# A change to a kernel

A Trainium2 kernel in raw Bass. Each change is traced through the code before it is run; then its result is given, and at the end why.

## The inputs

From the reference program:

~~~python
D_MODEL = 1024
BATCH = 1
SEQ = 1024
DEPTH = 1
MIX_WIDTH = D_MODEL
RWKV_WIDTH = MIX_WIDTH // 2
RWKV_HEAD_DIM = 64
RWKV_HEADS = RWKV_WIDTH // RWKV_HEAD_DIM
RWKV_DECAY_LORA = 64
RWKV_AAA_LORA = 64
RWKV_GATE_LORA = 128
RWKV_GN_EPS = 64e-5
GLA_WIDTH = MIX_WIDTH - RWKV_WIDTH
GLA_HEADS = 4
GLA_DV = GLA_WIDTH // GLA_HEADS
GLA_DK = GLA_DV // 2
GLA_KEY_WIDTH = GLA_HEADS * GLA_DK
GLA_GATE_LORA = 16
GLA_GATE_TEMP = 16.0
GLA_CHUNK = 64
CONV_WIDTH = 3
PLE_DIM = 256
D_FF = -(-8 * D_MODEL // (3 * 256)) * 256
NORM_EPS = 1e-6
RWKV_SPLITS = (RWKV_WIDTH, 2 * RWKV_WIDTH, 3 * RWKV_WIDTH,
               3 * RWKV_WIDTH + 2 * RWKV_DECAY_LORA,
               3 * RWKV_WIDTH + 2 * RWKV_DECAY_LORA + RWKV_AAA_LORA)
RWKV_IN_WIDTH = RWKV_SPLITS[-1] + RWKV_GATE_LORA
GLA_SPLITS = (2 * GLA_KEY_WIDTH + GLA_WIDTH, 2 * GLA_KEY_WIDTH + 2 * GLA_WIDTH)
GLA_IN_WIDTH = GLA_SPLITS[-1] + 2 * GLA_GATE_LORA
IN_WIDTH = RWKV_IN_WIDTH + GLA_IN_WIDTH
GRID_W = 64
def setup_inputs(seed=0):
    out = dict(first_inputs(seed))
    for name, value in second_inputs(seed + 1).items():
        if name != "x":
            out[name + "_2"] = value
    return out
def setup_inputs(seed=0):
    import zlib
    import numpy as np
    out = dict(_drawn_inputs(seed))
    spreads = {}
    factors = {'rwkv_ln_b': 5.857,
     'gla_a_up': 3.0,
     'ple_gate_b': 8.0,
     'ctx_2': 6.264,
     'c_ctx_2': 3.003,
     'b_ada_2': 3.407,
     'norm1_g_2': 8.0,
     'norm2_g_2': 22.074,
     'dw_bias_2': 36.919,
     'conv_ln_g_2': 51.803,
     'conv_ln_b_2': 47.371,
     'rpb_2': 25.1,
     'final_g_2': 21.769}
    for name, (base, spread) in spreads.items():
        noise = np.random.default_rng([zlib.crc32(name.encode()), seed]).standard_normal(out[name].shape)
        drawn = base * np.exp(spread * noise) if base else spread * noise
        out[name] = __import__('jax').numpy.asarray(drawn.astype(out[name].dtype))
    for name, factor in factors.items():
        out[name] = (out[name] * factor).astype(out[name].dtype)
    return out
~~~

## The kernel

This version passes the check below. Parts that the changes do not touch are left out, as marked.

~~~python
import math
from contextlib import ExitStack
import numpy as np
import concourse.bass as bass
from concourse import mybir
F32 = mybir.dt.float32
F32R = mybir.dt.float32r
ALU = mybir.AluOpType
ACTF = mybir.ActivationFunctionType
AX = mybir.AxisListType
PART = 128
TOK = 1024
HALF = 512
D = 1024
DC = D // PART
CH = 64
NBLK = TOK // PART
RW = 512
RPAIR = 4
LANES = 2 * RPAIR
LEVELS = 6
NSUB = 16
# ... lines 23 to 37 left out
def constants():
    c = {}
    f = np.float32
    c["ident"] = np.eye(PART, dtype=f)
    t = np.arange(PART)
    same = (t[:, None] // CH) == (t[None, :] // CH)
    s, q = t[:, None], t[None, :]
    c["tri"] = np.concatenate([DECAY * np.where(same, inc.astype(f) - 0.5, 0) for inc in (s <= q, s >= q)], 1).astype(f)
    tt = np.arange(CH)
    g, gm = np.zeros((2, CH, GSLOT, CH), f), np.zeros((2, CH, GLEV * CH + 1), f)
    for d in range(2):
        pos = tt if d == 0 else CH - 1 - tt
        ps, pq = pos[:, None], pos[None, :]
        for lev in range(GLEV):
            w = 2 ** lev
            mid = (pq // (2 * w)) * 2 * w + w
            g[d, :, lev + 1] = np.where(pq >= mid, (ps >= mid) & (ps <= pq), (ps > pq) & (ps < mid))
# ... lines 55 to 59 left out
    c["gsum"] = np.tile(g.transpose(1, 0, 2, 3).reshape(CH, -1), (2, 1))
    c["gla_mask"] = np.tile(gm.transpose(1, 0, 2).reshape(CH, -1), (2, 1))
    m = np.zeros((CH, 2, 2, CH), f)
    m[:, 0, 0] = tt[:, None] < tt[None, :]
    m[:, 0, 1] = tt[:, None] <= tt[None, :]
    m[:, 1, 0] = tt[:, None] > tt[None, :]
    m[:, 1, 1] = tt[:, None] >= tt[None, :]
    c["gram_mask"] = np.tile(m.reshape(CH, -1), (2, 1))
    lm = np.zeros((CH, LEVELS, 2, CH), f)
    for d in range(2):
        pos = tt if d == 0 else CH - 1 - tt
        for lev in range(LEVELS):
            w = 2 ** lev
            blk = pos // (2 * w)
# ... lines 74 to 80 stand in the diff
    c["head_sel"] = np.stack([t < CH, t >= CH], 1).astype(f)
    n = 16
    inv = (np.float32(10000.0) ** (-np.arange(n, dtype=f) / n)).astype(f)
    tok = np.arange(TOK)
    ch = np.arange(64)
    p = np.where((ch < 32)[:, None], (tok // GRID)[None, :], (tok % GRID)[None, :]).astype(f)
    ang = (p * inv[ch % n][:, None]).astype(f)
    sign = np.where((ch % 32) < 16, -1.0, 1.0).astype(f)[:, None]
    c["rope_cos"] = np.tile(np.cos(ang), (2, 1)).astype(f)
    c["rope_sin"] = np.tile(np.sin(ang) * sign, (2, 1)).astype(f)
    c["swap"] = (s == (q ^ 16)).astype(f)
    cs = np.clip(np.arange(GRID) - WIN_C // 2, 0, GRID - WIN_C)
    inside = (np.arange(GRID)[None, :] >= cs[:, None]) & (np.arange(GRID)[None, :] < cs[:, None] + WIN_C)
    c["col_mask"] = np.tile(np.where(inside, 0.0, NEG).astype(f), (2, 1))
# ... lines 95 to 98 left out
        self.sem, self.step, self.n, self.at = nc.alloc_semaphore(name), step, 0, {}
    def one(self, *name):
        self.n += 1
        if name:
            self.at[name] = self.n
        return self.sem, self.step
# ... lines 105 to 113 left out
class Engine(Count):
    def __init__(self, nc, name, eng):
        super().__init__(nc, name, 1)
        self.queue, self.e, self.seen = eng, Mute(), {}
    def wait_ge(self, *marks):
        for counter, n in marks:
            if counter.real and n > self.seen.get(counter, 0):
                self.seen[counter] = n
                self.e.wait_ge(counter.sem, n * counter.step)
# ... lines 123 to 141 left out
        self.rows, self.at, self.n = [], {}, 0
    def add(self, name, ap2d):
        self.at[name] = self.n
# ... lines 145 to 150 left out
class Kernel:
    def __init__(self, nc, ins, out):
        self.nc, self.i, self.out = nc, ins, out
        self.counters = []
        self.pe = self.engine("pe", nc.tensor)
        self.act = self.engine("act", nc.scalar)
        self.dve = self.engine("dve", nc.vector)
        self.pool = self.engine("pool", nc.gpsimd)
        self.sp = self.engine("sp", nc.sync)
        self.engines = (self.pe, self.act, self.dve, self.pool, self.sp)
        self.t_misc, self.t_h, self.t_st, self.t_in = (self.transfer(n) for n in ("t_misc", "t_h", "t_st", "t_in"))
        self.t_n, self.t_z, self.t_keep = (self.transfer(n) for n in ("t_n", "t_z", "t_keep"))
# ... lines 163 to 169 stand in the diff
        self.t_d = [self.transfer(f"t_d{n}") for n in range(2)]
        self.t_out = [self.transfer(f"t_out{n}") for n in range(2)]
        self.ps = nc.alloc_psum_tensor("ps", [PART, 8, HALF], F32)
        self.room, self.made, self.also = 0, 0, {}
        self.dram = {}
        for n, shape in (("h", (NBLK, PART, D)), ("rows", (4, D)), ("la", (NBLK, PART, 512)), ("sg", (2, NBLK + 1, PART, RW)), ("lo", (3, PART, TOK)),
                         ("nd", (2, LANES, 2, CH * CH + CH)), ("zd", (2, 8, 4, 2, 2, 16, 16)), ("v", (PART, 4, TOK)), ("y_gla", (PART, 4, TOK)),
                         ("rpb", (HEADS, RPB_R, GRID, PART))):
            self.dram[n] = nc.dram_tensor(f"{n}_dram", shape, F32, kind="Internal").ap()
    def engine(self, name, queue):
# ... lines 180 to 182 left out
    def transfer(self, name):
        t = Count(self.nc, name, 16)
        self.counters.append(t)
        return t
    def sb(self, name, shape, dt=F32):
        n = 4
        for s in shape[1:]:
            n *= s
        self.made += 1
        t = self.nc.alloc_sbuf_tensor_at(f"{name}_{self.made}", shape, dt, offset=self.base + self.room)
        self.room += -(-n // 32) * 32
        assert self.base + self.room <= self.nc.sbuf_usable_end, (name, self.room)
        return t
    def meet(self, me, name, *more):
        me.at["end", name] = me.n
        if more:
            self.also[name] = more
        me.wait_ge(*(other["end", name] for other in self.engines), *self.also.get(name, ()))
    def col(self, name, k=0, rows=PART):
        at = self.cols_at[name] + k
# ... lines 203 to 221 left out
        i, sb = self.i, self.sb
# ... lines 223 to 246 left out
        self.rows = sb("rows", [PART, self.nt, PART])
# ... lines 248 to 250 left out
    def plan_block1(self):
        sb = self.sb
# ... lines 253 to 307 left out
        put = self.put
# ... lines 309 to 312 left out
        self.r_alo, self.r_aup = put(144.0625, "r_alo", [CH, TOK]), put(148.0625, "r_aup", [CH, RW])
        self.r_hsel, self.r_omka, self.eye = put(151, "r_hsel", [PART, 2]), put(151.0625, "r_omka", [PART, 4]), put(150.5, "eye", [PART, CH])
        self.bb, self.kk = put(152, "r_bb", [PART, 4, TOK]), put(168, "r_kk", [PART, 4, TOK])
        self.r_wlo, self.r_sglo, self.r_inv = put(152, "r_wlo", [PART, TOK]), put(160, "r_sglo", [PART, TOK]), put(164, "r_inv", [PART, TOK])
        self.r_w0, self.r_sg, self.r_wup = put(96, "r_w0", [PART, 2, RW]), [put(100 + 4 * k, "r_sg", [PART, 2, RW]) for k in range(2)], put(108, "r_wup", [PART, RW])
        self.r_kw = [put(100 + 4 * k, "r_wide", [PART, TOK]) for k in range(2)]
        self.r_t = [put(at, "r_t", [PART, TOK]) for at in (96, 108, 96, 196)]
        self.mod_rows = put(148.0625, "mod_rows", [DC, 4 * PART])
        self.VT = put(96, "s_VT", [PART, NSUB, 4, CH])
        self.room = self.r0 + 112 * 1024
# ... lines 323 to 339 stand in the diff
        self.r_hsel2, self.r_v = put(122.5, "r_hsel", [PART, 2]), put(168, "r_v", [PART, 4, TOK])
        self.r_sq, self.r_wide = [put(at, "r_sq", [PART, TOK]) for at in (124, 128)], [put(at, "r_wide", [PART, TOK]) for at in (112, 136)]
    def split_ring(self, name):
        return [[self.sb(name + part, [PART, D], F32 if part == "r" else F32R) for k in range(2)] for part in "rhl"]
    def put(self, kb, name, shape, dt=F32):
        self.room = self.r0 + int(1024 * kb)
        return self.sb(name, shape, dt)
    def plan_tail(self):
        put, wide, rows = self.put, [PART, DC, TOK], [PART, NBLK, D]
# ... lines 349 to 473 left out
        sp, w = self.sp, blocks[j]
# ... lines 475 to 480 left out
        sp, w = self.sp, blocks[j]
# ... lines 482 to 492 left out
    def third_low_dve(self, tag, ring, blocks, j):
        dve, n = self.dve, blocks[j].shape[0] // PART * blocks[j].shape[1]
        dve.wait_ge(self.act[tag, "wh", j])
        dve.e.tensor_tensor(ring[2][j % 3][:, 0:n], ring[0][j % 3][:, 0:n], ring[1][j % 2][:, 0:n].bitcast(F32), ALU.subtract) \
# ... lines 497 to 503 left out
    def split_low(self, eng, tag, ring, blocks, j):
        n = blocks[j].shape[0] // PART * blocks[j].shape[1]
        eng.wait_ge(self.act[tag, "wh", j])
        if j >= 2:
            eng.wait_ge(self.pe[tag, j - 2])
        eng.e.tensor_tensor(ring[2][j % 2][:, 0:n], ring[0][j % 2][:, 0:n], ring[1][j % 2][:, 0:n].bitcast(F32), ALU.subtract) \
            .then_inc(*eng.one(tag, "wl", j))
# ... lines 511 to 566 left out
    def token_sums_pe(self, src, sel, col, nb, *name, bank=4):
        pe = self.pe
        for t in range(nb):
            mm = pe.e.matmul(self.ps[:, bank, col + 2 * t:col + 2 * t + 2], src[:, blk(t)], sel, start=True, stop=True)
        mm.then_inc(*pe.one(*name))
    def setup_sp(self):
        sp = self.sp
        sp.e.dma_start(self.ident[:], self.i["k_ident"]).then_inc(*self.t_misc.one("ident"))
        sp.wait_ge(self.dve["zeroed"])
        for at, k, src in self.columns.rows:
            sp.e.dma_start(self.rows[at % PART:at % PART + k, at // PART, 0:src.shape[1]], src).then_inc(*self.t_misc.one("rows"))
        self.meet(sp, "setup")
    def setup_pe(self):
        pe = self.pe
        pe.wait_ge(self.t_misc["rows"])
# ... lines 582 to 616 left out
        dve, at = self.dve, self.cols_at["norm_mix_pre"]
# ... lines 618 to 632 left out
    def gla_in_sp(self):
        sp, i, blocks = self.sp, self.i, self.gla_blocks()
# ... lines 635 to 641 left out
        for d in range(2):
            sp.e.dma_start(self.g_aup[16 * d:16 * d + 16, 256 * d:256 * d + 256], i["gla_a_up"][0, d]).then_inc(*self.t_misc.one())
            sp.e.dma_start(self.g_ab[:, 256 * d:256 * d + 256], i["gla_a_b"][0, d:d + 1, :].to_broadcast([PART, 256])) \
                .then_inc(*self.t_misc.one("g_ab"))
# ... lines 646 to 656 left out
        sp.e.dma_start(self.dram["la"].rearrange("n p c -> p n c"), self.g_la[:]).then_inc(*self.t_misc.one("la"))
        self.meet(sp, "gla_in", self.t_misc["la"], self.t_h["rpb"])
    def gla_in_pe(self):
        pe, blocks = self.pe, self.gla_blocks()
        def decays(t):
            pe.wait_ge(self.dve["alo"], self.t_misc["g_ab"], self.act["x_inv"])
# ... lines 663 to 666 left out
        after = {(j, 1): (lambda t=j - 2: decays(t)) for j in range(2, 6)}
        after[0, 1] = lambda: self.over_pe("x", NBLK, self.x_w[0][:].rearrange("p a b -> p (a b)"))
# ... lines 669 to 675 left out
        act, at, blocks = self.act, self.cols_at, self.gla_blocks()
# ... lines 677 to 711 left out
    def gla_in_dve(self):
# ... lines 713 to 726 left out
        for j in range(13):
# ... lines 728 to 738 left out
            elif j < 9:
                dve.c.tensor_scalar(o[:], z[:, 0:TOK], self.col("conv", n), None, ALU.mult).then_inc(*dve.one())
                dve.c.scalar_tensor_tensor(out=o[:], in0=z[:, 1:TOK + 1], scalar=self.col("conv", n + 8), in1=o[:], op0=ALU.mult, op1=ALU.add) \
                    .then_inc(*dve.one())
                dve.c.scalar_tensor_tensor(out=o[:], in0=z[:, 2:TOK + 2], scalar=self.col("conv", n + 16), in1=o[:], op0=ALU.mult, op1=ALU.add) \
# ... lines 744 to 746 left out
            for t in (2 * j - 4, 2 * j - 3) if 2 <= j < 6 else ():
                dve.wait_ge(self.pe["g_la", t], self.t_misc["g_ab"])
# ... lines 749 to 752 left out
            if j == 8:
                for n in range(2):
                    h = slice(4 * n, 4 * n + 4)
                    dve.wait_ge(self.act["ln", n])
                    dve.c.tensor_tensor(la[:, h], la[:, h], lb[:, h], ALU.subtract).then_inc(*dve.one("la", n))
# ... lines 758 to 761 left out
    def gla_scan_sp(self):
        sp, i, la = self.sp, self.i, self.dram["la"]
        sp.e.dma_start(self.g_eye[:], i["k_stack_eye"]).then_inc(*self.t_misc.one())
        sp.e.dma_start(self.gsum_raw[:], i["k_gsum"]).then_inc(*self.t_misc.one())
        sp.e.dma_start(self.gmask[:].rearrange("p a c -> p (a c)"), i["k_gla_mask"]).then_inc(*self.t_misc.one("gmask"))
# ... lines 767 to 779 left out
        at = self.gla_chunk(u)[d] * CH
# ... lines 781 to 797 left out
    def gla_scan_pe(self):
# ... lines 799 to 807 left out
        pe.wait_ge(act["gsum"], act["g_VT", 3], dve["g_VT", 7], self.t_misc["gmask"])
# ... lines 809 to 862 left out
    def gla_scan_act(self):
        pe, act, dve, ps = self.pe, self.act, self.dve, self.ps
        L = [slice(0, 2), slice(2, 4)]
        self.gla_high_act(0)
        act.wait_ge(self.t_misc["gmask"])
# ... lines 868 to 909 left out
    def gla_scan_dve(self):
        pe, act, dve, ps = self.pe, self.act, self.dve, self.ps
        L = [slice(0, 2), slice(2, 4)]
# ... lines 913 to 916 left out
        dve.wait_ge(act["gsum"], self.t_misc["gmask"])
# ... lines 918 to 927 left out
        for u in range(-2, NSUB):
# ... lines 929 to 940 left out
            if 0 <= u < NSUB - 1:
                S = self.g_S[(u + 1) % 2][:].rearrange("p (d l) v -> p d (l v)", d=2)
# ... lines 943 to 970 left out
    def gla_out_dve(self):
        dve = self.dve
        self.rsqrt_dve("go", 64, [self.pe["go_sums", 3]], ALU.mult, 1.0 / PART, ALU.add, 1e-6)
        for h in range(4):
# ... lines 975 to 979 left out
            dve.c.scalar_tensor_tensor(out=two(y), in0=two(y), scalar=self.col("gla_norm"), in1=self.ps[:, 6:8, :], op0=ALU.mult, op1=ALU.mult) \
# ... lines 981 to 991 left out
    def rwkv_dst(self, j):
        if j >= 3:
            return self.rkv[:, j + 1 if j < 7 else (j - 7) % 4, :], self.col("mu", (j + 1) % 12 if j < 11 else j - 11), PART
        return ((self.r_wlo[:], self.col("mu", 12), PART), (self.r_alo[:], self.col("mu_a", 0, CH), CH),
                (self.r_sglo[:], self.col("mu_g"), PART))[j]
    def rwkv_in_sp(self):
        sp, i, blocks, sg = self.sp, self.i, self.rwkv_blocks(), self.dram["sg"]
# ... lines 999 to 1002 left out
        for dst, src in ((self.r_hsel[:], i["k_head_sel"]), (self.r_aup[:], i["rwkv_a_up"][0]), (self.eye[:], i["k_stack_eye"])):
            sp.e.dma_start(dst, src).then_inc(*self.t_misc.one())
        for d in range(2):
            sp.e.dma_start(self.r_wup[CH * d:CH * d + CH, :], i["rwkv_w_up"][0, d]).then_inc(*self.t_misc.one())
            sp.e.dma_start(self.r_w0[:, d, :], i["rwkv_w0"][0, d:d + 1, :].to_broadcast([PART, RW])).then_inc(*self.t_misc.one("r_small"))
        def store(job):
            if job and job[0] == "sg":
                n = job[1]
                sp.wait_ge(self.act["sg", n])
                sp.e.dma_start(sg[0, n], self.r_sg[n % 2][:, 0]).then_inc(*self.t_r[n].one())
                sp.e.dma_start(sg[1, NBLK - 1 - n], self.r_sg[n % 2][:, 1]).then_inc(*self.t_r[n].one("sg", n))
        for j in range(15):
            store(self.RJOBS.get((j, 0)))
# ... lines 1016 to 1020 left out
            store(self.RJOBS.get((j, 1)))
# ... lines 1022 to 1026 left out
        for t, n in ((self.tri[:].rearrange("p a b -> p (a b)"), i["k_tri"]), (self.gram_mask[:].rearrange("p a b c -> p (a b c)"), i["k_gram_mask"]),
                     (self.lev_mask[:].rearrange("p a b c -> p (a b c)"), i["k_lev_mask"][:, 4 * 2 * CH:])):
            sp.e.dma_start(t, n).then_inc(*self.t_misc.one())
# ... lines 1030 to 1032 left out
        sp.e.dma_start(self.eye16[:].rearrange("p d b c -> p (d b c)"), i["k_eye16"]).then_inc(*self.t_misc.one("r_const"))
# ... lines 1034 to 1037 left out
    def rwkv_job_pe(self, kind, n):
        pe, act, dve, ps = self.pe, self.act, self.dve, self.ps
        if kind == "sg":
            pe.wait_ge(self.t_misc["r_small"], act["r_wlo"], dve["sg", n - 1] if n else act["xr_inv"])
# ... lines 1042 to 1060 left out
        else:
            pe.wait_ge(dve["r_sh", 7 + n], act["VT", n - 1] if n else act["av", 2])
            for b in range(NSUB):
                for H in H01:
                    tr = pe.e.matmul(ps[H, 6 + b // 8, (b % 8) * CH:(b % 8 + 1) * CH], self.rkv[H, n, b * CH:(b + 1) * CH], self.eye[H, :], start=True, stop=True)
            tr.then_inc(*pe.one("VT", n))
    def rwkv_in_pe(self):
        blocks, after = self.rwkv_blocks(), {}
# ... lines 1069 to 1080 left out
        self.pe.wait_ge(self.t_misc["r_const"], self.act["av", 3])
# ... lines 1082 to 1088 left out
    def rwkv_job_act(self, kind, n):
# ... lines 1090 to 1093 left out
        elif kind == "av":
# ... lines 1095 to 1099 left out
            act.e.activation(two(self.bb[:, n, :]), self.ps[:, 6:8, :], ACTF.Sigmoid, bias=self.col("rwkv_a0", n)).then_inc(*act.one("av", n))
            act.wait_ge(act["av", n])
            act.e.activation(self.r_t[n][:], self.bb[:, n, :], ACTF.Identity, scale=self.col("rwkv_k_a", n), bias=self.r_omka[:, n:n + 1]) \
# ... lines 1103 to 1110 left out
    def rwkv_in_act(self):
# ... lines 1112 to 1117 left out
        for j in range(15):
# ... lines 1119 to 1129 left out
            elif 4 <= j < 8:
                c = j - 4
                act.wait_ge(dve["r_sh", 3 + c])
                act.e.activation(self.kk[:, c, :], self.rkv[:, 4 + c, :], ACTF.Square, scale=self.col("rwkv_k_k", c)).then_inc(*act.one("kk_sq", c))
# ... lines 1134 to 1139 left out
    def rwkv_job_dve(self, kind, n):
# ... lines 1141 to 1151 left out
        elif kind == "over":
            dve.wait_ge(pe["kk%d" % n, "over"])
            dve.c.scalar_tensor_tensor(out=two(self.kk[:, n, :]), in0=two(self.rkv[:, 4 + n, :]), scalar=self.col("rwkv_k_k", n), in1=self.ps[:, 6:8, :],
# ... lines 1155 to 1170 left out
    def rwkv_in_dve(self):
# ... lines 1172 to 1179 left out
        for j in range(15):
# ... lines 1181 to 1191 left out
            dve.c.scalar_tensor_tensor(out=s[0:rows], in0=s[0:rows], scalar=0.5, in1=z[0:rows, 1:TOK + 1], op0=ALU.mult, op1=ALU.subtract) \
# ... lines 1193 to 1208 left out
        self.ada_gain_dve()
        dve.wait_ge(self.pe["mod_rows"])
        dve.e.tensor_copy(self.mod_rows[:], self.ps[0:DC, 5, :]).then_inc(*dve.one("mod_rows"))
        self.meet(dve, "rwkv_in")
    def rwkv_zero_pool(self):
        pool = self.pool
        pool.wait_ge(self.pe["r", 14])
        for x in (self.ZZ[0][:], self.ZZ[1][:], self.B[:, 0:4, :]):
            pool.e.memset(x, 0.0).then_inc(*pool.one())
    def blocks_there(self, eng, counter, n, xs):
# ... lines 1219 to 1225 stand in the diff
        if n >= 2:
            eng.wait_ge(self.pe["l4", n - 2, 1], self.dve["zz", n - 2, 1])
        for k in ks:
            eng.e.dma_start(self.ZZ[n % 2][16 * k:16 * k + 16, :, :, :, 16 * (k % 4):16 * (k % 4) + 16].rearrange("i x d w c -> i (x d w) c"),
                            zd[n % 2, k].rearrange("x d w i c -> i (x d w) c")).then_inc(*counter.one("in", n))
    def rwkv_scan_sp(self):
        sp, sg, pe, dve = self.sp, self.dram["sg"], self.pe, self.dve
        nd, zd = self.dram["nd"], self.dram["zd"]
# ... lines 1234 to 1256 stand in the diff
                         (self.r_sglo2[:], self.dram["lo"][2])):
            sp.e.dma_start(dst, src).then_inc(*self.t_misc.one("ro"))
        sp.e.dma_start(self.r_v[:], self.dram["v"]).then_inc(*self.t_keep.one("v_back"))
        self.meet(sp, "rwkv_scan", self.t_misc["ro"], self.t_keep["v_back"])
    def hb(self, d, b, at=0):
        return self.ps[:, 4 * d + b, at:at + 256].rearrange("p (l t) -> p l t", t=CH)
    def fb(self, d, b):
        return self.ps[:, 4 * d + b, :].rearrange("p (l t) -> p l t", t=PART)
    def heads_pe(self, d, b, wide, at, terms, *name):
        pe = self.pe
# ... lines 1267 to 1279 left out
    def right_sides_pe(self, u):
        pe, act, dve = self.pe, self.act, self.dve
        tok = [w[0] // CH for w in self.gla_where(u // 2, u % 2)]
        S, AR, MM = self.S[u % 2], self.AR[u % 3], self.MM[u % 3]
        for d in range(2):
            pe.wait_ge(dve["scaled", u, d], self.pool["zero"])
# ... lines 1286 to 1291 left out
    def rwkv_scan_pe(self):
        pe, act, dve, ps = self.pe, self.act, self.dve, self.ps
        for u in range(-2, NSUB):
            n, m = u + 2, u + 1
            sums = u % 2 == 0 and (u + 4) // 2 < NBLK
            if u >= 0:
                tok = [w[0] // CH for w in self.gla_where(u // 2, u % 2)]
                S, XT, AR, BKT, MM, NM = self.S[u % 2], self.XT[u % 2], self.AR[u % 3], self.BKT[u % 3], self.MM[u % 3], self.NM[u % 3]
                v = lambda l, H: self.VT[H, tok[l // 4], l % 4, :]
            if n < NSUB:
                AR_n = self.AR[n % 3]
                for w, name in ((0, "gb"), (1, "gk")):
                    for d in range(2):
# ... lines 1305 to 1307 left out
                        elif u == -1:
                            pe.wait_ge(act["BKT", 0, d])
# ... lines 1310 to 1314 left out
            if u == NSUB - 1:
                pe.wait_ge(self.t_misc["ro"])
                self.rwkv_bonus_pe(0, 0)
                pe.wait_ge(act["U", u, 0], act["U", u, 1])
            elif u >= 0:
                for d in range(2):
# ... lines 1321 to 1327 left out
                    self.heads_pe(d, 3, CH, 0, ((lambda l, H: BKT[H, l, 1, :], v), (lambda l, H: BKT[H, l, 0, :], lambda l, H: self.U[H, l, :])), "ss", u, d)
# ... lines 1329 to 1332 left out
            if n < NSUB:
                for d in range(2):
                    pe.wait_ge(dve["nm", n, d])
                    for x in range(4):
                        for w in range(2):
                            for H in H01:
                                tr = pe.e.matmul(ps[H, 4 * d, x * PART + w * CH:x * PART + (w + 1) * CH], self.BK[H, 4 * d + x, w, :], self.eye[H, :],
                                                 start=True, stop=True)
                    tr.then_inc(*pe.one("tr", n, d))
            if sums:
                pe.wait_ge(dve["S", u, 1] if u >= 0 else act["Ei", 0, 1])
                self.cum_pe((u + 4) // 2)
            if 0 <= m < NSUB:
# ... lines 1346 to 1352 stand in the diff
                    else:
                        pe.wait_ge(dve["xt", u, d])
                    self.heads_pe(d, 0, CH, 0, ((lambda l, H: NM_m[H, l, 0, :], lambda l, H: ZZ[H, l % 4, l // 4, 0, :]),), "p4", m, d)
                for d in range(2):
                    pe.wait_ge(dve["t4", m, d])
                    if n < NSUB:
                        pe.wait_ge(dve["mm", n, d])
                    for x in range(4):
                        for H in H01:
# ... lines 1362 to 1365 left out
                for d in range(2):
                    pe.wait_ge(dve["zz", m, d])
                    self.heads_pe(d, 0, CH, 0, ((lambda l, H: NM_m[H, l, 0, :], lambda l, H: ZZ2[H, l, 0, :]),), "p5", m, d)
                for d in range(2):
                    pe.wait_ge(dve["t5", m, d])
                    self.heads_pe(d, 1, CH, 0, ((lambda l, H: self.T[H, l, :], lambda l, H: ZZ2[H, l, 1, :]),), "l5", m, d)
        self.meet(pe, "rwkv_scan")
    def exps_act(self, t):
        act, pe, dve, ps = self.act, self.pe, self.dve, self.ps
        L = [slice(0, 4), slice(4, 8)]
        for d in range(2):
            cum = ps[:, 4 * d + 3, :].rearrange("p (l s t) -> p l s t", l=4, s=2)
            inc, edge, end = (slice(1, CH + 1), slice(0, CH))[d], (slice(0, 1), slice(CH, CH + 1))[d], (slice(CH - 1, CH), slice(0, 1))[d]
# ... lines 1379 to 1382 left out
            act.e.activation(self.Eb[:, L[d], :, edge], cum[:, :, :, end], ACTF.Exp, scale=-1.0).then_inc(*act.one())
            act.e.activation(self.En[:, L[d]], cum, ACTF.Exp, scale=-1.0).then_inc(*act.one("Ei", t, d))
    def rwkv_scan_act(self):
        pe, act, dve, ps = self.pe, self.act, self.dve, self.ps
        L = [slice(0, 4), slice(4, 8)]
        for u in range(-2, NSUB):
# ... lines 1389 to 1399 left out
                    act.e.activation(self.B[:, 0:4, tok:tok + CH], self.hb(d, 2), ACTF.Copy).then_inc(*act.one("y", u, d))
            if u + 2 < NSUB:
                for d in range(2):
                    act.wait_ge(pe["tr", u + 2, d])
                    act.e.activation(self.BKT[(u + 2) % 3][:, L[d]].rearrange("p l w c -> p l (w c)"), self.fb(d, 0), ACTF.Copy) \
                        .then_inc(*act.one("BKT", u + 2, d))
            if u % 2 == 0 and (u + 4) // 2 < NBLK:
                self.exps_act((u + 4) // 2)
        self.meet(act, "rwkv_scan")
# ... lines 1409 to 1443 stand in the diff
        rkv = self.rkv
        dve.e.memset(self.last[:], 1.0).then_inc(*dve.one())
        dve.wait_ge(self.t_misc["r_const"])
        for d in range(2):
            dve.at["scaled", 0, d] = dve.n
        def both(x, y):
            return bass.AP(tensor=x.tensor, offset=x.offset, ap=[x.ap[0], [y.offset - x.offset, 2]] + list(x.ap[1:]))
        def products(n):
            t, AR, BK, F = n // 2, self.AR[n % 3], self.BK, self.F[n % 3]
# ... lines 1453 to 1459 left out
            end = both(self.Eb[:, L[0], s, CH:CH + 1], self.Eb[:, L[1], s_b, 0:1])
# ... lines 1461 to 1465 left out
            dve.c.tensor_tensor(lanes(F[:]), lanes(self.last[:]), end, ALU.mult).then_inc(*dve.one())
# ... lines 1467 to 1470 left out
            dve.c.tensor_copy(lanes(self.last[:]), end).then_inc(*dve.one("pr", n))
        products(0)
        for u in range(-2, NSUB):
# ... lines 1474 to 1500 left out
            if 0 <= m < NSUB:
                for d in range(2):
                    dve.wait_ge(pe["p4", m, d])
                    dve.e.tensor_tensor(self.T[:, L[d]], self.hb(d, 0), rep(self.lev_mask[:, 0, d], 4), ALU.mult).then_inc(*dve.one("t4", m, d))
            if 0 <= m < NSUB:
                for d in range(2):
                    dve.wait_ge(pe["l4", m, d])
                    dve.e.tensor_tensor(self.ZZ2[:, L[d]], self.ZZ[m % 2][:, :, d],
                                        self.fb(d, 1).rearrange("p l (w c) -> p l w c", w=2), ALU.subtract).then_inc(*dve.one("zz", m, d))
# ... lines 1510 to 1523 stand in the diff
        sp.e.dma_start(self.B[:, 4:8, :], self.dram["y_gla"]).then_inc(*self.t_in.one("y_gla_back"))
        self.chunks_sp("o", self.o_w, "w_out")
        sp.wait_ge(self.pe["ro_sums", 3])
        self.row_sp(self.n_post, self.i["norm_mix_post"], self.t_b[0], "n_post")
        sp.wait_ge(self.pe["ro_bonus", 3])
        for t in range(NBLK):
            sp.e.dma_start(self.H[:, t, :], self.i["x"].rearrange("b (n p) c -> n p (b c)", p=PART)[t]).then_inc(*self.t_r[t].one("x", t))
        self.meet(sp, "rwkv_out", self.t_in["y_gla_back"])
    def chunks_sp(self, tag, dst, name, *free):
# ... lines 1533 to 1538 left out
    def low_in_place(self, eng, low, x, high, *name):
        eng.e.tensor_tensor(low, x, high.bitcast(F32), ALU.subtract).then_inc(*eng.one(*name))
# ... lines 1541 to 1548 left out
    def rwkv_out_pe(self):
# ... lines 1550 to 1595 left out
        pe.at["end", "rwkv_out"] = pe.n
        pe.wait_ge(dve["ro_m", 2])
    def rwkv_out_act(self):
# ... lines 1599 to 1614 left out
        def part(c):
# ... lines 1616 to 1636 left out
        part(0)
        part(1)
        part(2)
        part(3)
# ... lines 1641 to 1652 left out
    def rwkv_rk_dve(self, c):
        self.dve.e.scalar_tensor_tensor(out=self.rkv[:, c, :], in0=self.rkv[:, c, :], scalar=self.col("rwkv_r_k", c), in1=self.rkv[:, 4 + c, :],
                                        op0=ALU.mult, op1=ALU.mult).then_inc(*self.dve.one("ro_rk", c))
    def rwkv_out_dve(self):
# ... lines 1657 to 1677 left out
        def normed(c, base):
            y = self.B[:, c, :]
            dve.wait_ge(pe["ro_over", c])
            dve.c.scalar_tensor_tensor(out=two(y), in0=two(y), scalar=self.col("rwkv_ln_w", c), in1=ps[:, base:base + 2, :], op0=ALU.mult, op1=ALU.mult) \
                .then_inc(*dve.one("ro_m", c))
        def gated(c, base):
            y = self.B[:, c, :]
            dve.c.scalar_tensor_tensor(out=y, in0=y, scalar=self.col("rwkv_ln_b", c), in1=self.rkv[:, 8 + c, :], op0=ALU.add, op1=ALU.add) \
# ... lines 1686 to 1714 left out
    def square_act(self, tag, t, col, x, junk):
        act, c = self.act, slice(col + t, col + t + 1)
# ... lines 1717 to 1719 left out
    def inverse_dve(self, tag, t, col):
        dve = self.dve
        v, y, z = (self.st[:, k, col + t:col + t + 1] for k in range(3))
# ... lines 1723 to 1755 left out
        sp, i = self.sp, self.i
# ... lines 1757 to 1822 left out
    def mlp_sp(self, tag, f, nblk, ups, down, first, rows=lambda: None):
        sp, pe = self.sp, self.pe
# ... lines 1825 to 1830 left out
        sp.wait_ge(pe[first, "early"])
        load_up(0)
        sp.wait_ge(pe[first, NBLK - 1])
# ... lines 1834 to 1846 left out
    def part_dve(self, low, x, high, *name):
        self.dve.e.tensor_tensor(low, x, high.bitcast(F32), ALU.subtract).then_inc(*self.dve.one(*name))
    def mlp_pe(self, tag, f, nblk, nb, x, read, turn, ready, between=lambda: None):
        pe, act, dve, ps = self.pe, self.act, self.dve, self.ps
        def ups(g, order):
# ... lines 1852 to 1854 left out
            for b, h in order:
                pair = b if nb == 2 else s
                back = g - 1 if nb == 2 else g - 2
                if h == 0:
                    pe.wait_ge(read(back, b) if back >= 0 else dve[{"f": "n1", "m": "n7"}[tag], "h", NBLK - 2 + pair])
                if g < 2:
                    pe.wait_ge(*ready(h))
                for k in range(DC):
                    col = slice(b * D + k * PART, b * D + (k + 1) * PART)
                    for m, (w, v) in enumerate(((uh, 0), (uh, 1), (ul, 0))):
                        mm = pe.e.matmul(ps[:, 2 * pair + h, :], w[:, col], x[h][v][:, k, :], start=(k == 0 and m == 0), stop=(k == DC - 1 and m == 2))
# ... lines 1866 to 1886 left out
        if nb == 2:
            first, following = ups(0, [(0, 0), (1, 0), (0, 1), (1, 1)]), None
            run(first, 48)
            turn()
            run(first, 48)
        else:
            first, following = ups(0, plain), ups(1, plain)
            run(first, 24)
            run(following, 24)
            turn()
            run(first, 24)
# ... lines 1898 to 2004 left out
    def ple_sp(self):
        sp, i, pe = self.sp, self.i, self.pe
        sp.wait_ge(pe["f", "up", self.LAST, 1])
        sp.e.dma_start(self.p_row[:], i["p"].rearrange("a b (n p) c -> p (a b n) c", p=PART)).then_inc(*self.t_in.one("p"))
        sp.e.dma_start(self.pj[:], i["ple_proj"][0].rearrange("(c p) n -> p c n", p=PART)).then_inc(*self.t_misc.one("pj"))
# ... lines 2010 to 2071 left out
    def ple_act(self):
        act, pe, dve = self.act, self.pe, self.dve
        act.wait_ge(self.t_misc["pj"], dve["f", "hl", self.LAST])
# ... lines 2075 to 2208 left out
        dve, at = self.dve, self.cols_at
# ... lines 2210 to 2216 left out
    def mixers2_sp(self):
        sp, i, pe, act, dve = self.sp, self.i, self.pe, self.act, self.dve
        blocks = self.in2_blocks()
        sp.e.dma_start(self.crow[:], i["ctx_2"].rearrange("a (n p) c -> p (a n) c", p=PART)).then_inc(*self.t_in.one("ctx"))
        sp.e.dma_start(self.swap[:], i["k_swap"]).then_inc(*self.t_misc.one("swap"))
        for j in range(2, 20):
            self.split_load_sp("u", self.cw, blocks, j, self.pool if j == 2 else self.dve)
            if j == 15:
                sp.wait_ge(pe["VV", 3])
                sp.e.dma_start(self.rope[0][:], i["k_rope_cos"]).then_inc(*self.t_misc.one())
                sp.e.dma_start(self.rope[1][:], i["k_rope_sin"]).then_inc(*self.t_misc.one("rope"))
        sp.wait_ge(dve["ln_sum"])
        sp.e.dma_start(self.cmask[:], i["k_col_mask"]).then_inc(*self.t_misc.one())
        sp.e.dma_start(self.aeye[:], i["k_stack_eye"]).then_inc(*self.t_misc.one("a_const"))
        for h in range(HEADS):
            src = bass.AP(tensor=self.dram["rpb"].tensor, offset=h * RPB_R * GRID * PART + GRID - 1,
# ... lines 2233 to 2267 left out
    def swap_pe(self, c, src, base, *ready):
        pe = self.pe
        pe.wait_ge(self.t_misc["swap"], *ready)
# ... lines 2271 to 2296 left out
        after = {(j, 0): (lambda j=j: self.context_product_pe(j)) for j in range(8, 16)}
        after[0, 0] = lambda: self.hx_turn_pe(NBLK - 2)
        after[1, 0] = lambda: self.hx_turn_pe(NBLK - 1)
        after[1, 1] = self.context_pe
        for n in range(4):
            after[9 + n, 1] = lambda n=n: self.values_turn_pe(n)
        after[13, 1] = lambda: self.swap_pe(4, self.kr[:, 0, :], 6, act["u", 12], act["VV", 3])
        after[15, 1] = lambda: self.swap_pe(5, self.kr[:, 1, :], 6, act["u", 13], dve["rope", 4])
# ... lines 2305 to 2371 left out
    def norm_out_act(self):
        act, dve = self.act, self.dve
        for c in range(4):
            act.wait_ge(dve["conv", c])
            act.e.activation(self.Yc[:, c, :], self.Yc[:, c, :], ACTF.Silu, scale=self.col("conv_ln_g_2", c), bias=self.col("conv_ln_b_2", c)) \
# ... lines 2377 to 2384 left out
    def mixers2_dve(self):
# ... lines 2386 to 2403 left out
        def conv():
            for n in range(4):
                o, x = self.Yc[:, n, :], self.cp[:, n, :]
                dve.c.tensor_scalar(o, x[:, 0:TOK], self.col("dw", n), self.col("dw_bias_2", n), ALU.mult, ALU.add).then_inc(*dve.one())
                yield
                for w in range(1, TAPS):
                    dve.c.scalar_tensor_tensor(out=o, in0=x[:, w:w + TOK], scalar=self.col("dw", n + 4 * w), in1=o, op0=ALU.mult, op1=ALU.add) \
                        .then_inc(*dve.one())
                    yield
        def rope(c, base):
            src, dst = (self.q[:, c, :], self.qr[:, c, :]) if c < 4 else (self.kr[:, c - 4, :], self.kr[:, c - 4, :])
            dve.wait_ge(pe["rope", c], self.t_misc["rope"])
# ... lines 2416 to 2483 left out
        sp = self.sp
        self.meet(sp, "attention")
    def attention_pe(self):
# ... lines 2487 to 2528 left out
        pe.wait_ge(self.t_misc["a_const"])
# ... lines 2530 to 2580 left out
    def attention_dve(self):
        pe, act, dve, ps = self.pe, self.act, self.dve, self.ps
        dve.wait_ge(self.t_misc["a_const"])
# ... lines 2584 to 2624 left out
        sp, i = self.sp, self.i
# ... lines 2626 to 2773 left out
        sp, out = self.sp, self.out.rearrange("b (n p) c -> n p (b c)", p=PART)
# ... lines 2775 to 2778 left out
def kernel(**inputs):
# ... lines 2780 to 2782 left out
    given = {name: np.ascontiguousarray(a) for name, a in inputs.items()}
# ... lines 2784 to 2796 left out
~~~

## The check

Each version is built for the chip and then run in the instruction-level simulator with its race detector on. The run must end, and the outputs must be finite and agree with the reference within bounds. A version can fail by a data race, a semaphore race, a deadlock, NaN or inf, wrong values, a read of memory that it has not written, or a refusal by the build. The simulator fills memory that was never written with NaN and refuses most reads of bytes that still belong to an earlier tile. The race detector takes semaphore waits and drains, with what follows from them, as order. Queue order serves between TensorE's matmuls and transposes, except in the row-tile case below; on another engine it does not order a compute instruction's write after an earlier compute instruction's read, whatever the distance. It also counts as data races, when nothing orders them, two engines on one PSUM bank and 32-partition quadrant, reads included; two matmuls from different row tiles of one tiling mode into one bank and quadrant; and two Pool instructions in which different Q7 cores both read or both write the same 16 partitions, the cores being counted from each operand's start partition. A wait on an engine's compute instruction covers its earlier compute instructions. Most reads of SBUF or PSUM bytes last written under another tensor's name are refused, padding included.

## Change 1, to the kernel above

~~~diff
--- before.py
+++ after.py
@@ -74,7 +74,7 @@
             late = (pos % (2 * w)) >= w
             lm[:, lev, d] = (blk[:, None] == blk[None, :]) & late[:, None] & ~late[None, :]
     c["lev_mask"] = np.tile(lm.reshape(CH, -1), (2, 1))
-    c["eye16"] = np.tile(np.eye(16, dtype=f).reshape(1, 1, 256), (32, 2, 1)).reshape(32, 512)
+    c["eye16"] = np.tile(np.eye(16, dtype=f).reshape(1, 1, 256), (64, 2, 1)).reshape(64, 512)
     c["stack_eye"] = np.tile(np.eye(CH, dtype=f), (2, 1))
     hb = (t[:, None] // CH) == (t[None, :] // CH)
     c["head_ones"] = hb.astype(f)
@@ -163,7 +163,7 @@
         self.t_k, self.t_r = ([self.transfer(f"{n}{k}") for k in range(8)] for n in ("t_k", "t_r"))
         self.t_b = [self.transfer(f"t_b{k}") for k in range(4)]
         self.t_lat = [self.transfer(f"t_lat{k}") for k in range(2)]
-        self.t_zb, self.t_nb = self.transfer("t_zb"), self.transfer("t_nb")
+        self.t_zb, self.t_nb, self.t_zi = self.transfer("t_zb"), self.transfer("t_nb"), self.transfer("t_zi")
         self.t_x = [self.transfer(f"t_x{k}") for k in range(3)]
         self.t_a = [self.transfer(f"t_a{k}") for k in range(4)]
         self.t_w = [self.transfer(f"t_w{n}") for n in range(2)]
@@ -323,17 +323,19 @@
         self.tri, self.gram_mask, self.lev_mask = sb("tri", [PART, 2, PART]), sb("gram_mask", [PART, 2, 2, CH]), sb("lev_mask", [PART, 2, 2, CH])
         self.sig = sb("sig", [PART, 2, RW])
         self.En, self.Eb = sb("s_En", [PART, LANES, 2, CH]), sb("s_Eb", [PART, LANES, 2, CH + 1])
-        self.eye16, self.N16 = sb("eye16", [32, 2, 16, 16]), sb("s_N16", [32, 2, 16, 16])
+        self.eye16, N16 = sb("eye16", [64, 2, 16, 16]), sb("s_N16", [64, 2, 16, 16])
+        self.N16 = [N16[32 * k:32 * k + 32] for k in range(2)]
         self.XT, self.S = ([sb(n, [PART, LANES, CH]) for k in range(2)] for n in ("s_XT", "s_S"))
         self.T, self.Rn, self.U = (sb(n, [PART, LANES, CH]) for n in ("s_T", "s_Rn", "s_U"))
-        self.tmp16 = put(150, "s_tmp16", [32, 128])
+        self.tmp16 = put(150, "s_tmp16", [64, 128])
         self.room = self.r0 + 150 * 1024 + 800
         self.F, self.last = [sb("s_F", [PART, LANES, 1]) for k in range(3)], sb("s_last", [PART, LANES, 1])
         self.room = self.r0 + 32 * 1024
         self.AR, self.MM = ([sb(n, [PART, LANES, 2, CH]) for k in range(3)] for n in ("s_AR", "s_MM"))
         self.ZZ = [sb("s_ZZ", [PART, 4, 2, 2, CH]) for k in range(2)]
         self.room = self.r0 + 184 * 1024
-        self.BKT, self.ZZ2, self.Z16 = [sb("s_BKT", [PART, LANES, 2, CH]) for k in range(3)], sb("s_ZZ2", [PART, LANES, 2, CH]), sb("s_Z16", [32, 2, 2, 16, 16])
+        self.BKT, self.ZZ2, Z16 = [sb("s_BKT", [PART, LANES, 2, CH]) for k in range(3)], sb("s_ZZ2", [PART, LANES, 2, CH]), sb("s_Z16", [64, 2, 2, 16, 16])
+        self.Z16 = [Z16[32 * k:32 * k + 32] for k in range(2)]
         self.room = self.r0 + 16 * 1024
         self.NM, self.BK = [sb("s_NM", [PART, LANES, 2, CH]) for k in range(3)], sb("s_BK", [PART, LANES, 2, CH])
         self.r_sglo2, self.r_gup, self.r_hones = put(116, "r_sglo", [PART, TOK]), put(120, "r_gup", [PART, RW]), put(122, "r_hones", [PART, PART])
@@ -1219,7 +1221,7 @@
         nd = self.dram["nd"][n % 2]
         for x in xs:
             for d in range(2):
-                eng.e.dma_start(self.N16[8 * x:8 * x + 8, d], bass.AP(tensor=nd.tensor, offset=nd[4 * d + x].offset, ap=[[16 * CH + 16, 8], [CH, 16], [1, 16]])) \
+                eng.e.dma_start(self.N16[n % 2][8 * x:8 * x + 8, d], bass.AP(tensor=nd.tensor, offset=nd[4 * d + x].offset, ap=[[16 * CH + 16, 8], [CH, 16], [1, 16]])) \
                     .then_inc(*counter.one("in", n))
     def inverse_back(self, eng, counter, n, ks):
         zd = self.dram["zd"]
@@ -1234,23 +1236,28 @@
         def sig(t):
             sp.wait_ge(pe["cum", t - 1, 1])
             sp.e.dma_start(self.sig[:], sg[:, t].rearrange("d p c -> p d c")).then_inc(*self.t_in.one("sig", t))
+        def store(n):
+            sp.wait_ge(self.pool["x16", n])
+            sp.e.dma_start(zd[n % 2].rearrange("k x d w i c -> x k (d w i c)"), self.Z16[n % 2].rearrange("p d w i c -> p (d w i c)")) \
+                .then_inc(*self.t_z.one("out", n))
+        def back(n):
+            sp.wait_ge(self.t_z["out", n])
+            self.inverse_back(sp, self.t_zi, n, range(0, 8, 2))
         sig(1)
         for n in range(NSUB):
+            if n:
+                store(n - 1)
             sp.wait_ge(dve["nm", n, 1])
             for H in range(2):
                 sp.e.dma_start(nd[n % 2, :, H, 0:CH * CH].rearrange("l (p c) -> p l c", c=CH), self.NM[n % 3][H01[H], :, 0, :]).then_inc(*self.t_n.one("out", n))
             if n:
-                sp.wait_ge(self.t_z["out", n - 1], self.pool["zero"])
-                self.inverse_back(sp, self.t_z, n - 1, range(0, 8, 2))
+                back(n - 1)
             sp.wait_ge(self.t_n["out", n])
-            self.blocks_there(sp, self.t_n, n, range(0, 2))
+            self.blocks_there(sp, self.t_nb, n, range(0, 4))
             if n % 2 and (n + 3) // 2 < NBLK:
                 sig((n + 3) // 2)
-            sp.wait_ge(dve["x16", n])
-            sp.e.dma_start(zd[n % 2].rearrange("k x d w i c -> x k (d w i c)"), self.Z16[:].rearrange("p d w i c -> p (d w i c)")) \
-                .then_inc(*self.t_z.one("out", n))
-        sp.wait_ge(self.t_z["out", NSUB - 1])
-        self.inverse_back(sp, self.t_z, NSUB - 1, range(0, 8, 2))
+        store(NSUB - 1)
+        back(NSUB - 1)
         i = self.i
         sp.wait_ge(dve["pr", NSUB - 1])
         for dst, src in ((self.r_hones[:], i["k_head_ones"]), (self.r_hsel2[:], i["k_head_sel"]), (self.r_gup[:], i["rwkv_g_up"][0]),
@@ -1346,7 +1353,7 @@
                 self.right_sides_pe(m)
             if 0 <= m < NSUB:
                 NM_m, ZZ, ZZ2 = self.NM[m % 3], self.ZZ[m % 2], self.ZZ2
-                pe.wait_ge(self.t_z["in", m], self.t_zb["in", m])
+                pe.wait_ge(self.t_zi["in", m], self.t_zb["in", m])
                 for d in range(2):
                     if n < NSUB:
                         pe.wait_ge(act["BKT", n, d])
@@ -1409,35 +1416,31 @@
     def rwkv_scan_pool(self):
         pool = self.pool
         pool.e.memset(self.S[0][:], 0.0).then_inc(*pool.one("zero"))
-        for n in range(NSUB + 1):
-            if n:
-                pool.wait_ge(self.t_z["out", n - 1], pool["zero"])
-                self.inverse_back(pool, self.t_zb, n - 1, range(1, 8, 2))
-            if n < NSUB:
-                pool.wait_ge(self.t_misc["r_const"])
-                pool.e.tensor_copy(self.Z16[:, :, 1], self.eye16[:]).then_inc(*pool.one("one", n))
-                pool.wait_ge(self.t_n["out", n])
-                self.blocks_there(pool, self.t_nb, n, range(2, 4))
+        pool.wait_ge(self.t_misc["r_const"])
+        for n in range(NSUB):
+            if n >= 2:
+                pool.wait_ge(self.t_z["out", n - 2])
+            pool.c.tensor_copy(self.Z16[n % 2][:, :, 1], self.eye16[32 * (n % 2):32 * (n % 2) + 32]).then_inc(*pool.one("one", n))
+            self.substitute_pool(n)
+            pool.wait_ge(self.t_z["out", n], pool["zero"])
+            self.inverse_back(pool, self.t_zb, n, range(1, 8, 2))
         self.meet(self.pool, "rwkv_scan")
-    def substitute_dve(self, n, first, end):
-        dve = self.dve
-        if first == 0:
-            dve.wait_ge(self.pool["one", n])
-            dve.wait_ge(self.t_n["in", n], self.t_nb["in", n])
-        N, Z = self.N16[:, 0], self.Z16[:, 0, 1]
+    def substitute_pool(self, n):
+        pool, at = self.pool, 32 * (n % 2)
+        pool.wait_ge(self.t_nb["in", n])
+        N, Z = self.N16[n % 2][:, 0], self.Z16[n % 2][:, 0, 1]
         def both(x, second, first, rest):
             return bass.AP(tensor=x.tensor, offset=x.offset + first, ap=[x.ap[0], [second - first, 2]] + rest)
-        for s in range(first, end):
+        for s in range(15):
             p, q, k = 15 - s, s, 15 - s
             zn, nn = 512, 256
-            part = self.tmp16[:, 0:2 * k * (s + 1)].rearrange("p (d i c) -> p d i c", d=2, i=k)
+            part = self.tmp16[at:at + 32, 0:2 * k * (s + 1)].rearrange("p (d i c) -> p d i c", d=2, i=k)
             rows = both(Z, zn + (q + 1) * 16, p, [[16, k], [1, s + 1]])
             pivot = both(Z, zn + q * 16, p * 16 + p, [[0, k], [1, s + 1]])
             col = both(N, nn + (q + 1) * 16 + q, p, [[16, k], [0, s + 1]])
-            dve.c.tensor_tensor(part, col, pivot, ALU.mult).then_inc(*dve.one())
-            dve.c.tensor_tensor(rows, rows, part, ALU.subtract).then_inc(*dve.one())
-        if end == 15:
-            dve.c.tensor_copy(self.Z16[:, :, 0], self.Z16[:, :, 1].rearrange("p d i c -> p d c i")).then_inc(*dve.one("x16", n))
+            pool.c.tensor_tensor(part, col, pivot, ALU.mult).then_inc(*pool.one())
+            pool.c.tensor_tensor(rows, rows, part, ALU.subtract).then_inc(*pool.one())
+        pool.c.tensor_copy(self.Z16[n % 2][:, :, 0], self.Z16[n % 2][:, :, 1].rearrange("p d i c -> p d c i")).then_inc(*pool.one("x16", n))
     def rwkv_scan_dve(self):
         pe, act, dve, ps = self.pe, self.act, self.dve, self.ps
         L = [slice(0, 4), slice(4, 8)]
@@ -1510,14 +1513,10 @@
                 for d in range(2):
                     dve.wait_ge(pe["p5", m, d])
                     dve.e.tensor_tensor(self.T[:, L[d]], self.hb(d, 0), rep(self.lev_mask[:, 1, d], 4), ALU.mult).then_inc(*dve.one("t5", m, d))
-            if n < NSUB:
-                self.substitute_dve(n, 0, 4)
             if 0 <= m < NSUB:
                 for d in range(2):
                     dve.wait_ge(pe["l5", m, d])
                     dve.e.tensor_tensor(self.XT[m % 2][:, L[d]], self.ZZ2[:, L[d], 1], self.hb(d, 1), ALU.subtract).then_inc(*dve.one("xt", m, d))
-            if n < NSUB:
-                self.substitute_dve(n, 4, 15)
         self.meet(dve, "rwkv_scan")
     def rwkv_out_sp(self):
         sp = self.sp
~~~

### Trace

1. The hunks in order.
   - `eye16` constant: 32 rows become 64, still 512 columns.
   - New transfer counter `t_zi`.
   - Allocations: `eye16`, `N16`, `tmp16`, `Z16` go from 32 to 64 partitions. `N16` and `Z16` become lists of two 32-partition slices.
   - `blocks_there`: target is `N16[n % 2]`.
   - `rwkv_scan_sp`: helpers `store(n)` and `back(n)`. The store of n moves to the head of trip n+1 and waits on the Pool's `x16`. All four lanes of blocks go on `t_nb`, and the even read-backs go on `t_zi`.
   - `rwkv_scan_pe`: waits `t_zi["in", m]` in place of `t_z["in", m]`.
   - `rwkv_scan_pool` and `substitute_pool`: the substitution moves to the Pool.
   - `rwkv_scan_dve`: both `substitute_dve` calls go, with the waits on `pool["one"]`, `t_n["in"]` and `t_nb["in"]`.

2. Space. The per-partition bytes are unchanged: `eye16` 2 KiB, `N16` 2 KiB, `Z16` 4 KiB, `tmp16` 128 × 4 = 512 B. `tmp16` runs from 150 KiB to 150.5 KiB, and `F` begins at 150 KiB + 800 B. The largest `part` at s = 7 is 2·8·8 = 128 elements, which fits.

3. Operands on the Pool. All are SBUF and fp32, with a partition dim and three free dims at most. For odd n, does any operand start elsewhere than partition 32? `Z16[1]`, `N16[1]`, `eye16[32:64]` and `tmp16[32:64]` all start at 32, so one core reads and writes the same rows. The steps `zn = 512` and `nn = 256` are still the d strides. The new rows 32–63 of `eye16` come from the 64-row constant through `self.eye16[:]` under `r_const`, on which the Pool waits.

4. Do the Pool's own steps order each other? `part` is written, then read, then rewritten, each time through `pool.c`. The body of `c` is left out. `dve.c` chains dependent operations with no printed wait between them, and both queues are the same `Engine` class, so `c` is taken to wait on the engine's own count. That also separates core 0 on partitions 32–47 from core 2 of the earlier 128-partition memset.

5. Reuse of `N16`. `blocks_there(sp, t_nb, 2)` overwrites the slice of n = 0. SP has passed `store(1)`, hence `pool["x16", 1]`, which covers all Pool compute for n = 0. The same wait separates the `t_nb` groups: group n+1 is issued after `x16[n]`, which follows the Pool's wait for group n. This closes.

6. Reuse of `Z16`, `nd` and `zd`.
   - `Z16[n % 2]` is rewritten after `t_z["out", n - 2]`. This closes.
   - `nd[n % 2]` is rewritten after `x16[n-1]`, which follows `t_nb["in", n - 2]`. This closes.
   - `zd[n % 2]` is rewritten by `store(n)`, after SP waited `dve["nm", n, 1]` in trip n. The Vector queue reaches that at u = n−2, after `xt` of m = n−2, which waited `pe["l5", n-2]`. PE had then waited both read-backs of n−2. This closes too.
   - `NM[n % 3]` against `nm` of n+3: the chain `t_n["out", n]`, blocks, `x16`, `t_z`, read-back, `l5[n]` stands before u = n+1. This closes.

7. Deadlock. In SP trip n, `store(n-1)` needs `x16[n-1]`, which needs blocks n−1 from the previous trip and the Pool's `inverse_back` of n−2. That needs `t_z["out", n-2]` and `l4[n-4]`, both earlier. `nm[n]` needs nothing of read-back n−1: it is wanted by PE for `tr` before the m block. No cycle appears in the printed lines.

8. The `t_z` counter. `store(n)` follows `x16[n]`, before which the Pool waited `t_z["out", n-1]`, and SP waited it in `back(n-1)`. Only one group is in flight, so this closes.

9. The `t_zb` counter. Can the increments of two groups be in flight while PE waits for the first? The waiter is `pe.wait_ge(self.t_zi["in", m], self.t_zb["in", m])`. The Pool issues four DMAs per n, so group 0 brings the count to 4·16 = 64 and group 1 to 128. In the old code the Pool's group n waited `t_z["out", n]`, behind `dve["x16", n]`. The Vector queue issued that in u = n−2, after waiting `pe["l5", n-1]`, so PE had already passed its wait for group n−1. That order came through the substitution sitting on the Vector queue.

10. The new prerequisites of the Pool's group 1, by hand:
   - `t_z["out", 1]`, from `store(1)` at the head of SP trip 2.
   - `store(1)` needs `pool["x16", 1]`, which needs `t_nb["in", 1]`.
   - Those blocks follow, in SP trip 1, `store(0)`, `dve["nm", 1, 1]` (u = −1, emitted before `p4` of m = 0 is waited) and `back(0)`. `back(0)` waits only `t_z["out", 0]`.
   - In trip 1 `sig(2)` waits `pe["cum", 1, 1]`, which PE issues at u = −2.
   - `inverse_back` has `if n >= 2`, so it adds no wait for n = 1.

   Nothing here requires `t_zb["in", 0]` to be complete, or PE to have waited for it at u = −1. The Pool itself never waits on `t_zb`.

11. A middle trip, n = 8. `inverse_back(pool, t_zb, 8, ...)` waits `pe["l4", 6, 1]` and `dve["zz", 6, 1]`. PE waits for group 7 later, at u = 6. SP's last Vector mark is `nm[8]`, u = 6 on that queue, which follows only `l5[6]`. So group 8 can add to `t_zb` while group 7 is in flight, and PE's wait for 8·64 = 512 can be met partly by group 8.

12. Could queue order on the Pool close it? The Trainium skill's page on DMA says engines finish independently, completion is not FIFO per issuing engine, and two DMAs in flight on one semaphore can let the earlier wait pass early. The two buffers `ZZ[n % 2]` do not help the counter, which is one for both.

13. `t_zi` on SP. `back(n)` in trip n+1 follows `nm[n+1]`, after `l5[n-1]`, so group n−1 is complete. The last is different: `back(15)` stands after the loop with only `store(15)`, `t_z["out", 15]` and `l4[13]` before it. `nm[15]` gives only `l5[13]`, so group 14 is not ordered before group 15. The same fault occurs once here.

14. Tail loads. `r_hones`, `r_sglo2` and the rest wait on `dve["pr", NSUB - 1]`, which follows the last exponentials and so the last `cum`. No new conflict shows.

15. Weighing. Space, operands, buffer reuse and progress close. The one fault is the lost order between successive read-back groups on `t_zb` from n = 1 on, and on `t_zi` at the end. It is a missing happens-before relation, so a detector that goes by waits should meet it on any schedule. A consequent early read of `ZZ` would be secondary. The forecast is a semaphore race, first at PE's wait for `t_zb["in", 0]` against the group of n = 1.

Verdict before the run: it fails with a semaphore race (chance of passing: 7 in 100).

### Result

The version failed with a semaphore race.

~~~text
SemaphoreRace: Pool (I-29679) increments semaphore 134:t_zb from 64 to 80 and is not ordered after PE (I-5075)'s wait for it >= 64, which can be met by Pool (I-29609) (incremented it to 16), Pool (I-29610) (incremented it to 32), Pool (I-29611) (incremented it to 48), Pool (I-29612) (incremented it to 64) and also by Pool (I-29610) (incremented it to 32), Pool (I-29611) (incremented it to 48), Pool (I-29612) (incremented it to 64) and this update: on hardware the wait may pass after either.
~~~

## Trying a fix

Steps 9 and 10 found it: I-29609 to I-29612 are `t_zb` group 0, reaching 64; I-29679, raising 64 to 80, opens group 1, unordered after PE's I-5075. Step 13's last `t_zi` group has the same slip. A counter per parity mends both, as group n waits `l4` of n-2.

~~~diff
--- before.py
+++ after.py
@@ -164,5 +164,6 @@
         self.t_b = [self.transfer(f"t_b{k}") for k in range(4)]
         self.t_lat = [self.transfer(f"t_lat{k}") for k in range(2)]
-        self.t_zb, self.t_nb, self.t_zi = self.transfer("t_zb"), self.transfer("t_nb"), self.transfer("t_zi")
+        self.t_nb = self.transfer("t_nb")
+        self.t_zb, self.t_zi = ([self.transfer(f"{n}{k}") for k in range(2)] for n in ("t_zb", "t_zi"))
         self.t_x = [self.transfer(f"t_x{k}") for k in range(3)]
         self.t_a = [self.transfer(f"t_a{k}") for k in range(4)]
@@ -1243,5 +1244,5 @@
         def back(n):
             sp.wait_ge(self.t_z["out", n])
-            self.inverse_back(sp, self.t_zi, n, range(0, 8, 2))
+            self.inverse_back(sp, self.t_zi[n % 2], n, range(0, 8, 2))
         sig(1)
         for n in range(NSUB):
@@ -1354,5 +1355,5 @@
             if 0 <= m < NSUB:
                 NM_m, ZZ, ZZ2 = self.NM[m % 3], self.ZZ[m % 2], self.ZZ2
-                pe.wait_ge(self.t_zi["in", m], self.t_zb["in", m])
+                pe.wait_ge(self.t_zi[m % 2]["in", m], self.t_zb[m % 2]["in", m])
                 for d in range(2):
                     if n < NSUB:
@@ -1424,5 +1425,5 @@
             self.substitute_pool(n)
             pool.wait_ge(self.t_z["out", n], pool["zero"])
-            self.inverse_back(pool, self.t_zb, n, range(1, 8, 2))
+            self.inverse_back(pool, self.t_zb[n % 2], n, range(1, 8, 2))
         self.meet(self.pool, "rwkv_scan")
     def substitute_pool(self, n):
~~~

Groups n and n-2 now share a counter, and group n is issued after `pe["l4", n - 2, 1]`, which follows PE's wait for group n-2. The first two groups have separate counters, and the last pair on SP too. Two more semaphores are needed; the message's index 134 leaves likely room below 256. No new wait means no new deadlock. The remaining risk is a left-out use of either counter, or a data race or Pool core hazard that the first fault hid. Chance of passing: 84 in 100.

The patched version passed the check.

The patched version passes, so the patch with all its hunks holds in the simulator (not run on a chip). It cures the fault: each wait counts one parity's groups, and no wait was added, so successive groups may still overlap. It gives up two more semaphores. The forecast's guess that they fit, and that no left-out line uses either counter, held. The `t_zi` hunks were not tested alone. The printed lines show no further place to mend.

## Why change 1 failed

For a wait for at least a count of DMA increments, an increment that it did not count is safe only when it is ordered after the wait or after the increments that the wait counted. The first DMA of group 1 had neither order. The Trainium skill's DMA page supports the rule: two DMAs in flight on one semaphore can fill each other's count. Before the change, `dve["x16", n]` came after Vector's wait for `pe["l5", n - 1]` and supplied the order. On a chip PE could read `ZZ` before all of group 0 has landed, so harm is possible (not run).

The trace in hindsight. Steps 9, 10 and 11 decided it and hold: the lost order through Vector's `l5` wait, the list of what group 1 does need, and the middle trip. The recount holds: 4·16 = 64, 128 after group 1, 512 for groups 0 to 7, and 128 elements of `part` at s = 7. Step 13's second fault, `t_zi` before group 15, stands in the printed code, but no message named it; the patched version removes it by parity as well. Step 4 rested on the left-out body of `c`. The patched version leaves those lines alone and passes, which settles that doubt for the simulator, along with space, operands and progress.

To carry over. When work moves to another engine, list the waits that went with it and check, for each semaphore shared by successive DMA groups, that the increments of every group are still ordered after the consumer's wait for the group before, or after that group's own increments; where neither order is left, separate counters serve if each one keeps such an order between its own groups.
